# Transformer block with attention, spatial gating and product-key expert retrieval

A Trainium2 kernel in raw Bass, and a series of changes to it. Each change is traced through the code, then its result is given.

The sync engine streams 25 weight blocks through four slots of `ring`, and each slot is refilled only after a semaphore shows that its previous block has been used. The tensor engine forms the modulated input projections, the causal attention, the spatial gate and the output projections in eight PSUM banks, while the vector and scalar engines empty the banks, normalise, apply softmax and save results to SBUF. For each tile and head, a retrieval phase then scores product keys, picks 16 experts, gathers their rows by indirect DMA, takes dot products on the vector engine and accumulates weighted rows on the tensor engine through diagonal matrices. Counting semaphores such as `piece_ready`, `piece_saved`, `gate_saved` and `v_used` order the engines, and `link` makes the vector engine wait for its own previous instruction.

## The inputs

The reference program's inputs, by name, type and shape:

~~~text
x: float32 [1, 256, 1024]
c: float32 [1, 1024]
w_cond: float32 [1, 1024, 6144]
b_cond: float32 [1, 6144]
w_in: float32 [1, 1024, 4608]
w_attn_up: float32 [1, 512, 1024]
w_gmlp_up: float32 [1, 512, 1024]
w_out: float32 [1, 1024, 1024]
sgu_ln_g: float32 [1, 8, 64]
sgu_ln_b: float32 [1, 8, 64]
w_spatial: float32 [1, 8, 128, 128]
b_spatial: float32 [1, 8, 128]
ln1_g: float32 [1, 1024]
ln1_b: float32 [1, 1024]
w_peer_q: float32 [1, 1024, 2048]
peer_sub_keys: float32 [1, 8, 2, 128, 128]
peer_u: float32 [1, 16384, 1024]
peer_v: float32 [1, 16384, 1024]
ln2_g: float32 [1, 1024]
ln2_b: float32 [1, 1024]
~~~

## The kernel

This version passes the check below. Parts that the changes do not touch are left out, as marked.

~~~python
from contextlib import ExitStack
import concourse.bass as bass
from concourse import mybir
F32 = mybir.dt.float32
I32 = mybir.dt.int32
U32 = mybir.dt.uint32
ALU = mybir.AluOpType
ACT = mybir.ActivationFunctionType
AX_X = mybir.AxisListType.X
P = 128
SEQ = 256
D = 1024
TILES = SEQ // P
KC = D // P
HEADS = 8
HD = 64
WIDTH = HEADS * HD
WC = WIDTH // P
BLK = 512
SLOTS = 4
PAIRS = TILES * HEADS
NKEYS = 128
TOPK = 16
GROUP = 8
SHIFT, MASK = 4, TOPK - 1
ALPHA = 2.0 ** 0.25
EPS = 1e-5
LOWEST = -3.0e38
FAR = -1.0e30
STREAM = [("c", 0), ("c", 1), ("c", 2), ("c", 3), ("in", 0), ("in", 1), ("c", 4), ("in", 2), ("c", 5), ("c", 6),
          ("in", 3), ("c", 7), ("in", 4), ("c", 8), ("in", 5), ("c", 9), ("in", 6), ("c", 10), ("in", 7), ("c", 11),
          ("in", 8), ("ua", 0), ("ug", 0), ("o", 0), ("o", 1)]
SLOT = {b: n % SLOTS for n, b in enumerate(STREAM)}
TURN = {b: n // SLOTS for n, b in enumerate(STREAM)}
IN_Q, IN_K, IN_V, IN_GU, IN_GV, IN_GA, IN_GG = 0, 1, 2, 3, 4, 5, 7
PIECES = 18
DVE_ROWS = (1, 3, 5)
PE_ROWS = tuple(e for e in range(GROUP) if e not in DVE_ROWS)
GT1, SH2, SC2, GT2 = range(4)
LN_G, LN_B = 0, 1
UROW, VROW, ROWS = 4, 12, 16
def build(nc, x, c, w_cond, b_cond, w_in, w_attn_up, w_gmlp_up, w_out, sgu_ln_g, sgu_ln_b,
          w_spatial, b_spatial, ln1_g, ln1_b, w_peer_q, peer_sub_keys, peer_u, peer_v, ln2_g, ln2_b, out):
    with ExitStack() as ctx:
        def sb(name, shape, dt=F32):
            return ctx.enter_context(nc.sbuf_tensor(name, shape, dt))
        def sem(name):
            return ctx.enter_context(nc.semaphore(name))
# ... lines 49 to 81 left out
        EARLY = 6
# ... lines 83 to 118 left out
        def row(first, e):
            r = (first + e) % ROWS
            return ring[:, r * D:(r + 1) * D]
        u_ring = [row(UROW, e) for e in range(GROUP)]
        v_ring = [row(VROW, e) for e in range(GROUP)]
        def slot(b):
            return ring[:, SLOT[b] * KC * BLK:(SLOT[b] + 1) * KC * BLK]
        bank = [ctx.enter_context(nc.psum_tensor(f"bank{i}", [P, BLK], F32)) for i in range(8)]
        PIECE_BANKS = (0, 1)
        SCORE_BANKS = (2, 3)
        TURN_BANK, GATE_BANK, ATTN_BANK, COND_BANK = 4, 5, 6, 7
        UP_BANKS = ((0, 1, 4, 5), (4, 5, 2, 3))
        OUT_BANKS = ((2, 3), (4, 5))
        XT_BANKS, HT_BANKS = (2, 3, 4, 5), (6, 7)
        WT_BANKS = (2, 3, 4, 5, 6, 2)
        Q_BANK, QT_BANK = 0, 1
        ACC_BANKS = ((2, 3), (4, 5))
# ... lines 136 to 207 left out
        def hold(engine, turn, s, value):
            engine.wait_ge(s, value)
            engine.sem_inc(turn, 1)
        block = ctx.enter_context(nc.Block())
        @block.sync
        def _(sp):
# ... lines 214 to 218 left out
            up_of = {"ua": w_attn_up[0].rearrange("(k p) n -> p k n", p=P),
                     "ug": w_gmlp_up[0].rearrange("(k p) n -> p k n", p=P)}
            sp.dma_start(x_sb[:], x[0].rearrange("(t p) d -> p t d", p=P)).then_inc(x_in, 16)
            for n, b in enumerate(STREAM):
                kind, i = b
                if n >= SLOTS:
                    old, j = STREAM[n - SLOTS]
                    if old == "c":
                        sp.wait_ge(cacc_ready, j + 1)
                        if j < 4:
                            sp.wait_ge(cond_sum, j + 1)
                    elif old == "in":
                        sp.wait_ge(piece_ready, 2 * j + 2)
                    else:
                        sp.wait_ge(up_ready, KC)
                if kind in up_of:
                    sp.dma_start(slot(b).rearrange("p (k n) -> p k n", k=WC), up_of[kind]).then_inc(w_arrived[SLOT[b]], 16)
                else:
                    dst, src = slot(b).rearrange("p (k n) -> p k n", k=KC), w_of[kind][:, :, i * BLK:(i + 1) * BLK]
                    if b == ("c", 3):
                        sp.dma_start(dst[:, 0:KC // 2, :], src[:, 0:KC // 2, :]).then_inc(c3_first, 16)
                        dst, src = dst[:, KC // 2:KC, :], src[:, KC // 2:KC, :]
                    sp.dma_start(dst, src).then_inc(w_arrived[SLOT[b]], 16)
                if b == ("c", 4):
                    sp.dma_start(cond[:].rearrange("p a n -> p (a n)"),
                                 b_cond[0:1, 2 * D:6 * D].broadcast_to([P, 4 * D])).then_inc(bcond_in[1], 16)
                if b == ("c", 10):
                    sp.dma_start(ln1[:, LN_G, :], ln1_g[0:1, :].broadcast_to([P, D])).then_inc(ln1_in, 16)
                    sp.dma_start(ln1[:, LN_B, :], ln1_b[0:1, :].broadcast_to([P, D])).then_inc(ln1_in, 16)
            wq_of = w_peer_q[0].rearrange("(k p) n -> p k n", p=P)
            for h in range(HEADS):
                if h == 0:
                    sp.wait_ge(attn_ready, HEADS)
                    sp.wait_ge(gate_saved, 2)
                if h >= EARLY:
                    sp.wait_ge(merged, 4 * (h - EARLY + 1))
                sp.dma_start(wpq[:, h * KC * 256:(h + 1) * KC * 256].rearrange("p (k n) -> p k n", k=KC),
                             wq_of[:, :, h * 256:(h + 1) * 256]).then_inc(wpq_in[int(h >= EARLY)], 16)
            sp.wait_ge(cond_sum, 12)
            sp.dma_start(ln2[:, LN_G, :], ln2_g[0:1, :].broadcast_to([P, D])).then_inc(ln2_in, 16)
            sp.dma_start(ln2[:, LN_B, :], ln2_b[0:1, :].broadcast_to([P, D])).then_inc(ln2_in, 16)
            for t in range(TILES):
                for i in range(2):
                    sp.wait_ge(out_ready, 2 * t + i + 1)
                    cols = slice(i * BLK, (i + 1) * BLK)
                    sp.dma_start(out[0, t * P:(t + 1) * P, cols], h_sb[:, t, cols]).then_inc(out_stored, 16)
            sp.wait_ge(out_stored, 16 * 2 * TILES)
        @block.gpsimd
        def _(pool):
# ... lines 268 to 270 left out
            nc.gpsimd.memset(zero_tile[:], 0.0).then_inc(consts, 1)
            nc.gpsimd.iota(iota_i[:, 0:P], pattern=[[1, P]], base=0, channel_multiplier=-1).then_inc(consts, 1)
            nc.gpsimd.iota(iota_i[:, P:3 * P], pattern=[[1, 2 * P]], base=-P, channel_multiplier=-1).then_inc(consts, 1)
            nc.gpsimd.iota(iota_i[:, 3 * P:3 * P + TOPK], pattern=[[1, TOPK]], base=0, channel_multiplier=0).then_inc(consts, 1)
            pool.wait_ge(consts, 7)
            nc.gpsimd.affine_select(out=ident[:], in_=ident[:], compare_op=ALU.not_equal, fill=1.0, base=0,
                                    pattern=[[-1, P]], channel_multiplier=1).then_inc(consts, 1)
            nc.gpsimd.tensor_copy(negdist, iota_i[:, 0:3 * P]).then_inc(consts, 1)
            nc.gpsimd.tensor_copy(iota16[:], iota_i[:, 3 * P:3 * P + TOPK]).then_inc(consts, 1)
            pool.wait_ge(consts, 10)
            nc.gpsimd.affine_select(out=negdist[:, 0:P], in_=negdist[:, 0:P], compare_op=ALU.is_ge, fill=FAR, base=0,
                                    pattern=[[-1, P]], channel_multiplier=1).then_inc(consts, 1)
            nc.gpsimd.affine_select(out=negdist[:, P:3 * P], in_=negdist[:, P:3 * P], compare_op=ALU.is_ge, fill=FAR,
                                    base=P, pattern=[[-1, 2 * P]], channel_multiplier=1).then_inc(consts, 1)
            pool.wait_ge(spat_in, 16)
            nc.gpsimd.affine_select(out=spat_nat, in_=spat_nat, compare_op=ALU.is_ge, fill=0.0, base=0,
                                    pattern=[[0, HEADS], [-1, P]], channel_multiplier=1).then_inc(spat_masked, 1)
            def gather_pair(i, a):
                p = 2 * i + a
                def gather(table, dst, e, k, landed):
                    nc.gpsimd.indirect_dma_start(
                        out=dst[e], out_offset=None, in_=table[0],
                        in_offset=bass.IndirectOffsetOnAxis(ap=idx[:, k:k + 1], axis=0)).then_inc(landed[e], 16)
# ... lines 294 to 308 left out
        def _(act):
# ... lines 310 to 313 left out
            def root(n):
                act.wait_ge(var_ready, n + 1)
                nc.scalar.activation(std[:, n, 0:1], moments[:, n, 1:2], ACT.Sqrt, bias=eps[:]).then_inc(std_ready, 1)
# ... lines 317 to 319 left out
            def save_wT(n):
                act.wait_ge(wT_ready, n + 1)
                dst = spatT[:, 4 * n:4 * n + 4, :] if n < 2 else keysT[:, 4 * n - 8:4 * n - 4, :]
                nc.scalar.activation(dst.rearrange("p g t -> p (g t)"), bank[WT_BANKS[n]][:], ACT.Copy).then_inc(wT_saved, 1)
# ... lines 324 to 337 left out
            def save_h2T(t):
                act.wait_ge(h2T_ready, t + 1)
                for r in range(2):
                    nc.scalar.activation(hT[:, 4 * r:4 * r + 4, t * P:(t + 1) * P],
                                         bank[HT_BANKS[r]][:].rearrange("p (k n) -> p k n", n=P), ACT.Copy).then_inc(h2T_saved, 1)
            def piece(n):
                b, half = n // 2, n % 2
                act.wait_ge(piece_ready, n + 1)
                src = bank[PIECE_BANKS[n % 2]][:]
                two = slice(2 * half, 2 * half + 2)
                if b == IN_Q:
                    ins = nc.scalar.activation(qT[:, two, :].rearrange("p c t -> p (c t)"), src, ACT.Copy, scale=HD ** -0.5)
                elif b == IN_K:
                    ins = nc.scalar.activation(kT[:, two, :].rearrange("p c t -> p (c t)"), src, ACT.Copy)
                elif b == IN_V:
                    ins = nc.scalar.activation(v_sb[:, half, :], src, ACT.Copy)
                elif b == IN_GU:
                    ins = nc.scalar.activation(uT[:, two, :].rearrange("p c t -> p (c t)"), src, ACT.Gelu)
                elif b == IN_GV:
                    ins = nc.scalar.activation(gv[:, half, :], src, ACT.Gelu)
                else:
                    which = int(b >= IN_GG)
                    first = 4 * (b - (IN_GG if which else IN_GA)) + 2 * half
                    ins = nc.scalar.activation(gates_v[:, :, first:first + 2, which, :],
                                               src.rearrange("p (c t n) -> p t c n", c=2, t=TILES), ACT.Tanh, scale=0.5)
                ins.then_inc(piece_saved, 1)
            for n in range(2 * IN_GA):
                piece(n)
# ... lines 366 to 373 left out
            for j in range(HEADS + 2):
                if j < HEADS:
                    for t in range(TILES):
                        act.wait_ge(max_ready, 2 * j + t + 1)
                        cols = slice(0, P) if t == 0 else slice(P, 3 * P)
                        nc.scalar.activation(probs[:, j % 2, cols], probs[:, j % 2, cols], ACT.Exp, bias=amax[:, j, t:t + 1],
                                             accum_out=asum[:, 0, j, t:t + 1]).then_inc(exp_done, 1)
                    piece(2 * IN_GA + j)
                if 1 <= j <= HEADS:
                    act.wait_ge(turned, j)
                    if j >= 3:
                        act.wait_ge(attn_ready, j - 2)
                    nc.scalar.activation(probsT[:, (j - 1) % 2, :], bank[TURN_BANK][:, 0:3 * P], ACT.Copy).then_inc(turned_saved, 1)
                if j >= 3 and j % 2 == 1:
                    m = (j - 3) // 2
                    act.wait_ge(attn_ready, 2 * m + 2)
                    nc.scalar.activation(attnT[:, m, :], bank[ATTN_BANK][:, (m % 2) * SEQ:(m % 2 + 1) * SEQ],
                                         ACT.Copy).then_inc(attn_saved, 1)
            def save_scores(p):
                if not (isinstance(p, int) and p == 0):
                    act.wait_ge(q_ready, p)
                    nc.scalar.activation(q_tok, bank[Q_BANK][:, 0:256], ACT.Copy).then_inc(q_saved, 1)
                act.wait_ge(qT_ready, p + 1)
                nc.scalar.activation(qTs.rearrange("p c t -> p (c t)"), bank[QT_BANK][:, 0:256], ACT.Copy).then_inc(qT_saved, 1)
                act.wait_ge(s_ready, p + 1)
                nc.scalar.activation(sc, bank[QT_BANK][:, 256:512], ACT.Copy).then_inc(s_saved, 1)
            def softmax_exp(p, a):
                act.wait_ge(best_ready, p + 1)
                nc.scalar.activation(expv[:, a, :], best, ACT.Exp, bias=nbest[:, a:a + 1],
                                     accum_out=esum[:, a:a + 1]).then_inc(wexp_done, 1)
            def weigh(i, a, following=True):
                p = 2 * i + a
                if following:
                    save_scores(p + 1)
                for g in range(2):
                    n = 2 * p + g
                    act.wait_ge(dots_done, GROUP * n + 2 * GROUP)
                    nc.scalar.activation(gcol[:, g, :], acol[:, g, :], ACT.Gelu).then_inc(gelu_done, 1)
                    act.wait_ge(wts_ready, n + 1)
                    for e in PE_ROWS if (following, g) == (False, 1) else range(GROUP):
                        if e % 2 == 0:
                            act.wait_ge(v_used, GROUP * n + e + 2)
                        nc.scalar.activation(diag[:, e, :], ident[:], ACT.Copy, scale=wts[:, g, e:e + 1]).then_inc(diag_ready, 1)
                    if g == 0 and following:
# ... lines 418 to 436 left out
        def _(dve):
            steps = [0]
            def link(ins):
                steps[0] += 1
                ins.then_inc(dve_step, 1)
                dve.wait_ge(dve_step, steps[0])
            V = nc.vector
            def variance(n, src):
                for i in range(2):
                    last = V.bn_stats(stats[:, n, i, :], src[:, i * BLK:(i + 1) * BLK])
                    if i == 0:
                        last.then_inc(dve_step, 1)
                        steps[0] += 1
                link(last)
                V.bn_aggr(moments[:, n, :], stats[:, n, :, :].rearrange("p a b -> p (a b)")).then_inc(var_ready, 1)
            def normalise(n, dst, src):
                dve.wait_ge(std_ready, n + 1)
                link(V.reciprocal(std[:, n, 1:2], std[:, n, 0:1]))
                return V.tensor_scalar(dst, src, moments[:, n, 0:1], std[:, n, 1:2], ALU.subtract, ALU.mult)
# ... lines 456 to 464 left out
            def cond_block(n):
                b = ("c", n)
                if n == 3:
                    dve.wait_ge(c3_first, 16)
                else:
                    dve.wait_ge(w_arrived[SLOT[b]], 16 * (TURN[b] + 1))
                if n >= 2:
                    dve.wait_ge(cond_sum, n - 1)
                w = slot(b).rearrange("p (k n) -> p k n", k=KC)
                acc = cacc[:, n % 2, :]
                link(V.tensor_scalar(acc, w[:, 0, :], c_col[:, 2, 0:1], None, ALU.mult))
                last_row = KC - 2 if n < 4 else KC - 1
                for k in range(1, last_row + 1):
                    if n == 3 and k == KC // 2:
                        dve.wait_ge(w_arrived[SLOT[b]], 16)
                    ins = V.scalar_tensor_tensor(out=acc, in0=w[:, k, :], scalar=c_col[:, 2, k:k + 1], in1=acc,
                                                 op0=ALU.mult, op1=ALU.add)
                    if k < last_row:
                        link(ins)
                ins.then_inc(cacc_ready, 1)
            def cond_save(n):
                dve.wait_ge(cond_sum, n + 1)
                row = n // 2 - 2
                part = cond[:, row, (n % 2) * BLK:(n % 2 + 1) * BLK]
                one = 0.0 if row == SH2 else 1.0
                V.scalar_tensor_tensor(out=part, in0=bank[COND_BANK][:], scalar=one, in1=part,
                                       op0=ALU.add, op1=ALU.add).then_inc(cond_saved, 1)
            for n in range(4):
                cond_block(n)
            dve.wait_ge(cond_sum, 4)
            V.tensor_copy(mod1[:, 0, :], bank[COND_BANK][:, 0:KC]).then_inc(mod1_ready, 1)
            V.tensor_scalar(mod1[:, 1, :], bank[COND_BANK][:, KC:2 * KC], 1.0, None, ALU.add).then_inc(mod1_ready, 1)
            dve.wait_ge(mod1_ready, 2)
            dve.wait_ge(xT_ready, 1)
            for r in (1, 3):
                for m in range(2):
                    k = 2 * r + m
                    V.tensor_scalar(hT[:, k, :], bank[XT_BANKS[r]][:, m * SEQ:(m + 1) * SEQ], mod1[:, 1, k:k + 1],
                                    mod1[:, 0, k:k + 1], ALU.mult, ALU.add).then_inc(hT_saved_dve, 1)
            dve.wait_ge(bcond_in[1], 16)
            for n in range(4, 9):
                cond_block(n)
                if n > 4:
                    cond_save(n - 1)
            cond_save(8)
            def wide(v):
                return v.unsqueeze(2).broadcast_to([P, 2 * HEADS, HD])
            sq = scratch.rearrange("p (g n) -> p g n", n=HD)
            dve.wait_ge(piece_saved, 2 * IN_GV + 2)
            link(V.tensor_reduce(gst[:, 0, :], gv_g, AX_X, ALU.add))
            link(V.tensor_scalar(gst[:, 0, :], gst[:, 0, :], 1.0 / HD, None, ALU.mult))
# ... lines 516 to 525 left out
                    link(ins)
            ins.then_inc(vv_ready, 1)
            def save_gate(r):
                dve.wait_ge(gate_ready, r + 1)
                if r == 0:
                    dve.wait_ge(b_spat_in, 32)
                else:
                    dve.wait_ge(gate_saved, r)
                part = uT[:, 2 * r:2 * r + 2, :].rearrange("p c t -> p (c t)")
                gate = scratch[:, 0:BLK]
                link(V.tensor_tensor(gate.rearrange("p (c t n) -> p c t n", c=2, t=TILES),
                                     bank[GATE_BANK][:].rearrange("p (c t n) -> p c t n", c=2, t=TILES),
                                     b_spat[:, 2 * r:2 * r + 2, :].unsqueeze(2).broadcast_to([P, 2, TILES, P]), ALU.add))
                V.tensor_tensor(part, part, gate, ALU.mult).then_inc(gate_saved, 1)
            dve.wait_ge(consts, 12)
            for j in range(HEADS):
                pj = probs[:, j % 2, :]
                if j >= 2:
                    dve.wait_ge(turned, j - 1)
                dve.wait_ge(scores_ready, j + 1)
# ... lines 546 to 552 left out
                for t in range(TILES):
                    cols = slice(0, P) if t == 0 else slice(P, 3 * P)
                    V.tensor_scalar(pj[:, cols], pj[:, cols], asum[:, 1, j, t:t + 1], None, ALU.mult).then_inc(probs_ready, 1)
                if j in (0, 2, 4):
                    cond_block(9 + j // 2)
# ... lines 558 to 562 left out
            def merge(t):
                tmp = scratch[:, 0:BLK]
                for r in range(KC // 2):
                    n = (KC // 2) * t + r
                    dve.wait_ge(up_ready, n + 1)
                    if n:
                        dve.wait_ge(merged, n)
                    g0 = (t * KC + 2 * r) * 2 * P
                    link(V.scalar_tensor_tensor(out=tmp, in0=gates[:, g0:g0 + BLK], scalar=1.0, in1=bank[UP_BANKS[t][r]][:],
                                                op0=ALU.add, op1=ALU.mult))
                    halves = tmp.rearrange("p (k a n) -> p k a n", k=2, a=2)
                    V.tensor_tensor(hT[:, 2 * r:2 * r + 2, t * P:(t + 1) * P], halves[:, :, 0, :], halves[:, :, 1, :],
                                    ALU.add).then_inc(merged, 1)
            dve.wait_ge(piece_saved, PIECES)
            merge(0)
            def residual(n, t, banks, gate, halve, dst, ready, counts, base=None):
                for i in range(2):
                    cols = slice(i * BLK, (i + 1) * BLK)
                    dve.wait_ge(ready, counts[i])
                    link(V.scalar_tensor_tensor(out=dst[:, cols], in0=bank[banks[i]][:], scalar=halve,
                                                in1=cond[:, gate, cols], op0=ALU.mult, op1=ALU.mult))
                    if base is None:
                        link(V.scalar_tensor_tensor(out=dst[:, cols], in0=x_sb[:, t, cols], scalar=ALPHA,
                                                    in1=dst[:, cols], op0=ALU.mult, op1=ALU.add))
                    else:
                        link(V.tensor_tensor(dst[:, cols], dst[:, cols], base[:, cols], ALU.add))
                    link(V.bn_stats(stats[:, n, i, :], dst[:, cols]))
                V.bn_aggr(moments[:, n, :], stats[:, n, :, :].rearrange("p a b -> p (a b)")).then_inc(var_ready, 1)
            def scale_shift(n, dst, src, g, b):
                dve.wait_ge(var_ready, n + 1)
                link(V.scalar_tensor_tensor(out=src, in0=src, scalar=moments[:, n, 0:1], in1=g,
                                            op0=ALU.subtract, op1=ALU.mult))
                dve.wait_ge(std_ready, n + 1)
                link(V.reciprocal(std[:, n, 1:2], std[:, n, 0:1]))
                for i in range(2):
                    cols = slice(i * BLK, (i + 1) * BLK)
                    yield V.scalar_tensor_tensor(out=dst[:, cols], in0=src[:, cols], scalar=std[:, n, 1:2], in1=b[:, cols],
                                                 op0=ALU.mult, op1=ALU.add)
            TOPK_STEPS = 23
            class Steps:
                def __init__(self, p, n):
                    self.p, self.n = p, n
                def __call__(self, *many):
                    for ins in many:
                        self.n += 1
                        ins.then_inc(topk_step, 1)
                    hold(dve, dve_turn, topk_step, self.p * TOPK_STEPS + self.n)
            HALF_STEPS = 11
# ... lines 611 to 625 left out
            def topk_sums(p, a):
# ... lines 627 to 648 left out
                V.scalar_tensor_tensor(out=idx[:, a * TOPK:(a + 1) * TOPK], in0=sel[:, 0:TOPK], scalar=float(NKEYS),
                                       in1=sel[:, TOPK:2 * TOPK], op0=ALU.mult, op1=ALU.add).then_inc(idx_ready, 1)
            def weights(p, a, g):
                if g == 0:
                    dve.wait_ge(wexp_done, p + 1)
                    V.reciprocal(rsum[:, a:a + 1], esum[:, a:a + 1]).then_inc(rsum_ready, 1)
                dve.wait_ge(rsum_ready, p + 1)
                dve.wait_ge(gelu_done, 2 * p + g + 1)
                V.scalar_tensor_tensor(out=wts[:, g, :], in0=gcol[:, g, :], scalar=rsum[:, a:a + 1],
                                       in1=expv[:, a, g * GROUP:(g + 1) * GROUP], op0=ALU.mult, op1=ALU.mult).then_inc(wts_ready, 1)
            def dots(i, a, t, following=True):
                p = 2 * i + a
                for g in range(2):
                    for e in range(GROUP):
                        dve.wait_ge(u_in[e], 16 * (2 * p + g + 1))
                        V.tensor_tensor_reduce(u_ring[e], u_ring[e], h_sb[:, t, :], 1.0, 0.0, ALU.mult, ALU.add,
                                               acol[:, g, e:e + 1]).then_inc(dots_done, 1)
                    if g == 0 and following:
                        topk_halves(p + 1)
                    weights(p, a, g)
                    if g == 0 and following:
                        topk_sums(p + 1, 1 - a)
            def norm_and_modulate(t):
                n = 2 + 2 * t
                ht, xt = h_sb[:, t, :], x_sb[:, t, :]
                residual(n, t, OUT_BANKS[t], GT1, 0.5, ht, o_ready, (2 * t + 1, 2 * t + 2))
                for i, half in enumerate(scale_shift(n, xt, ht, ln1[:, LN_G, :], ln1[:, LN_B, :])):
                    link(half)
                    link(V.bn_stats(stats[:, n + 1, i, :], xt[:, i * BLK:(i + 1) * BLK]))
                V.bn_aggr(moments[:, n + 1, :], stats[:, n + 1, :, :].rearrange("p a b -> p (a b)")).then_inc(var_ready, 1)
                dve.wait_ge(var_ready, n + 2)
                link(V.scalar_tensor_tensor(out=ht, in0=xt, scalar=moments[:, n + 1, 0:1], in1=cond[:, SC2, :],
                                            op0=ALU.subtract, op1=ALU.mult))
                dve.wait_ge(std_ready, n + 2)
                link(V.reciprocal(std[:, n + 1, 1:2], std[:, n + 1, 0:1]))
                for i in range(2):
                    cols = slice(i * BLK, (i + 1) * BLK)
                    V.scalar_tensor_tensor(out=ht[:, cols], in0=ht[:, cols], scalar=std[:, n + 1, 1:2],
                                           in1=cond[:, SH2, cols], op0=ALU.mult, op1=ALU.add).then_inc(h2_ready, 1)
            def own_rows():
                n, t = 2 * PAIRS - 1, TILES - 1
                base = u_ring[0]
                dve.wait_ge(wts_ready, n + 1)
                dve.wait_ge(dots_done, GROUP * (n + 2))
                for e in DVE_ROWS:
                    dve.wait_ge(v_in[e], 16 * (n + 1))
# ... lines 695 to 698 left out
                                                    op0=ALU.mult, op1=ALU.add))
                link(V.tensor_tensor(base, base, cond[:, GT2, :], ALU.mult))
                link(V.scalar_tensor_tensor(out=base, in0=x_sb[:, t, :], scalar=ALPHA, in1=base, op0=ALU.mult, op1=ALU.add))
                return base
            def finish(t, base=None):
                n, ht = 6 + t, h_sb[:, t, :]
                if t == 0:
                    residual(n, t, ACC_BANKS[t], GT2, 1.0, ht, v_used, 2 * (GROUP + HEADS * TOPK,))
                else:
                    residual(n, t, ACC_BANKS[t], GT2, 1.0, ht, acc_ready, (1, 2), base)
                for half in scale_shift(n, ht, ht, ln2[:, LN_G, :], ln2[:, LN_B, :]):
                    half.then_inc(out_ready, 1)
            dve.wait_ge(ln1_in, 32)
            dve.wait_ge(cond_saved, 8)
            norm_and_modulate(0)
            dve.wait_ge(h2_ready, 2)
# ... lines 715 to 734 left out
        def _(pe):
            T = nc.tensor
# ... lines 737 to 742 left out
            last.then_inc(xT_ready, 1)
            pe.wait_ge(bcond_in[0], 16)
            T.matmul(bank[COND_BANK][:, 0:2 * KC], b1, ident[0:2 * KC, 0:2 * KC], start=True, stop=False, skip_group_check=True)
            def cond_columns(n):
# ... lines 747 to 759 left out
            for n in range(4):
                cond_columns(n)
            def cond_total(n):
                pe.wait_ge(cacc_ready, n + 1)
                if n > 4:
                    pe.wait_ge(cond_saved, n - 4)
                T.matmul(bank[COND_BANK][:], ones[:], cacc[:, n % 2, :], start=True, stop=True).then_inc(cond_sum, 1)
            def turn_weights(n):
                if n == 5:
                    pe.wait_ge(wT_saved, 1)
                for g in range(4):
                    src = spat_nat[:, 4 * n + g, :] if n < 2 else keys_nat[:, 4 * n - 8 + g, :]
                    last = T.transpose(bank[WT_BANKS[n]][:, g * P:(g + 1) * P], src, ident[:])
                last.then_inc(wT_ready, 1)
            def arrived(b):
                pe.wait_ge(w_arrived[SLOT[b]], 16 * (TURN[b] + 1))
            def piece(n):
                b, half = n // 2, n % 2
                w = slot(("in", b)).rearrange("p (k n) -> p k n", k=KC)
                if half == 0:
                    arrived(("in", b))
                if n >= 2:
                    pe.wait_ge(piece_saved, n - 1)
                dst = bank[PIECE_BANKS[n % 2]]
                if b in (IN_V, IN_GV):
                    for k in range(KC):
                        last = T.matmul(dst[:], hT[:, k, half * P:(half + 1) * P], w[:, k, :], start=(k == 0), stop=(k == KC - 1))
                else:
                    for m in range(2):
                        col = (2 * half + m) * P
                        for i, k in enumerate(HT_ORDER):
                            if (n, m) == (0, 0):
                                pe.wait_ge(hT_saved_dve if k // 2 % 2 else hT_saved_act, i // 2 + 1)
                            last = T.matmul(dst[:, m * SEQ:(m + 1) * SEQ], w[:, k, col:col + P], hT[:, k, :],
                                            start=(i == 0), stop=(i == KC - 1))
                last.then_inc(piece_ready, 1)
            HT_ORDER = (0, 2, 1, 3, 4, 6, 5, 7)
            for b in range(IN_GA):
                piece(2 * b)
                piece(2 * b + 1)
                if b == 1:
                    pe.wait_ge(spat_masked, 1)
                    turn_weights(0)
                    turn_weights(1)
                if b == 2:
                    pe.wait_ge(keys_in, 16)
                    for n in range(2, 6):
                        turn_weights(n)
                cond_total(4 + b)
            def scores(j):
                rows = slice(HD * (j % 2), HD * (j % 2) + HD)
                if j == 0:
                    pe.wait_ge(wT_saved, 6)
                if j >= 2:
                    pe.wait_ge(max_ready, 2 * j - 2)
                dst = bank[SCORE_BANKS[j % 2]]
                T.matmul(dst[:, 0:P], qT[rows, j // 2, 0:P], kT[rows, j // 2, 0:P], start=True, stop=True)
                T.matmul(dst[:, P:3 * P], qT[rows, j // 2, P:SEQ], kT[rows, j // 2, :], start=True, stop=True).then_inc(scores_ready, 1)
            def turn(j):
                pe.wait_ge(probs_ready, 2 * j + 2)
                if j:
                    pe.wait_ge(turned_saved, j)
                for m in range(3):
                    last = T.transpose(bank[TURN_BANK][:, m * P:(m + 1) * P], probs[:, j % 2, m * P:(m + 1) * P], ident[:])
                last.then_inc(turned, 1)
            def attend(j):
                pe.wait_ge(turned_saved, j + 1)
                if j % 2 == 0 and j >= 2:
                    pe.wait_ge(attn_saved, j // 2)
                rows = slice(HD * (j % 2), HD * (j % 2) + HD)
                col = (j // 2 % 2) * SEQ
                dst = bank[ATTN_BANK]
                vh = [v_sb[:, t, j * HD:(j + 1) * HD] for t in range(TILES)]
                pt = probsT[:, j % 2, :]
                T.matmul(dst[rows, col:col + P], vh[0], pt[:, 0:P], start=True, stop=True)
                T.matmul(dst[rows, col + P:col + SEQ], vh[0], pt[:, P:2 * P], start=True, stop=False)
                T.matmul(dst[rows, col + P:col + SEQ], vh[1], pt[:, 2 * P:3 * P], start=False, stop=True).then_inc(attn_ready, 1)
            def spatial(r):
                if r == 0:
                    pe.wait_ge(vv_ready, 1)
                else:
                    pe.wait_ge(gate_saved, r)
                for g in range(4 * r, 4 * r + 4):
                    rows = slice(HD * (g % 2), HD * (g % 2) + HD)
                    for t in range(TILES):
                        col = (g // 2 % 2) * SEQ + t * P
                        dst = bank[GATE_BANK][rows, col:col + P]
                        last = T.matmul(dst, gv[:, t, g * HD:(g + 1) * HD], spatT[:, g, :], start=True, stop=True)
                last.then_inc(gate_ready, 1)
            for j in range(HEADS + 2):
                if j < HEADS:
                    scores(j)
                    piece(2 * IN_GA + j)
                if 1 <= j <= HEADS:
                    turn(j - 1)
                if j >= 2:
                    attend(j - 2)
                if j in (2, 4, 6):
                    cond_total(8 + j // 2)
                if j in (4, 6):
                    spatial(j // 2 - 2)
            ups = [(slot((kind, 0)).rearrange("p (k n) -> p k n", k=WC), src) for kind, src in (("ua", attnT), ("ug", uT))]
            def up(t):
                for r in range(KC // 2):
                    if t == 1 and r == 2:
                        pe.wait_ge(var_ready, 3)
                    for k2 in range(2):
                        n = 2 * r + k2
                        for m, (w, src) in enumerate(ups):
                            for k in range(WC):
                                last = T.matmul(bank[UP_BANKS[t][r]][:, (2 * k2 + m) * P:(2 * k2 + m + 1) * P],
                                                w[:, k, n * P:(n + 1) * P], src[:, k, t * P:(t + 1) * P],
                                                start=(k == 0), stop=(k == WC - 1))
                    last.then_inc(up_ready, 1)
            def project(t):
                for m in range(2):
                    arrived(("o", m))
                    w = slot(("o", m)).rearrange("p (k n) -> p k n", k=KC)
                    for k in range(KC):
                        if m == 0 and k % 2 == 0:
                            pe.wait_ge(merged, KC // 2 * t + k // 2 + 1)
                        last = T.matmul(bank[OUT_BANKS[t][m]][:], hT[:, k, t * P:(t + 1) * P], w[:, k, :],
                                        start=(k == 0), stop=(k == KC - 1))
                    last.then_inc(o_ready, 1)
            def transpose_h(t):
                for k in range(KC):
                    if k % (KC // 2) == 0:
                        pe.wait_ge(h2_ready, 2 * t + k // (KC // 2) + 1)
                    last = T.transpose(bank[HT_BANKS[k // 4]][:, k % 4 * P:(k % 4 + 1) * P], h_sb[:, t, k * P:(k + 1) * P], ident[:])
                last.then_inc(h2T_ready, 1)
            def retrieve(p, t):
                h = p - HEADS * t
                if isinstance(p, int) and p == 0:
                    for m in range(2):
                        for k in range(KC):
                            last = T.matmul(bank[QT_BANK][:, m * P:(m + 1) * P], wpq[:, k * 256 + m * P:k * 256 + (m + 1) * P],
                                            hT[:, k, t * P:(t + 1) * P], start=(k == 0), stop=(k == KC - 1))
                else:
                    for k in range(KC):
                        last = T.matmul(bank[Q_BANK][:, 0:256], hT[:, k, t * P:(t + 1) * P],
                                        wpq[:, bass.ds((h * KC + k) * 256, 256)], start=(k == 0), stop=(k == KC - 1))
                    last.then_inc(q_ready, 1)
                    pe.wait_ge(q_saved, p)
                    for m in range(2):
                        last = T.transpose(bank[QT_BANK][:, m * P:(m + 1) * P], q_tok[:, m * P:(m + 1) * P], ident[:])
                last.then_inc(qT_ready, 1)
                pe.wait_ge(qT_saved, p + 1)
                for m in range(2):
                    last = T.matmul(bank[QT_BANK][:, (2 + m) * P:(3 + m) * P], qTs[:, m, :],
                                    keysT[:].rearrange("p m n -> p (m n)")[:, bass.ds((2 * h + m) * NKEYS, NKEYS)],
                                    start=True, stop=True)
                last.then_inc(s_ready, 1)
            def clear(t):
                for m in range(2):
                    last = T.matmul(bank[ACC_BANKS[t][m]][:, 0:BLK], zeros, h_sb[:, t, m * BLK:(m + 1) * BLK], start=True,
                                    stop=False, skip_group_check=True)
                return last
            def add_rows(i, a, t, following=None):
                p = 2 * i + a
                if following is not None:
                    pe.wait_ge(s_saved, p + 1)
                    retrieve(p + 1, following)
                for g in range(2):
                    n = 2 * p + g
                    rows = PE_ROWS if (following, g) == (None, 1) else range(GROUP)
                    for i, e in enumerate(rows):
                        pe.wait_ge(v_in[e], 16 * (n + 1))
                        pe.wait_ge(diag_ready, GROUP * n + i + 1)
                        end = isinstance(p, int) and p % HEADS == HEADS - 1 and (g, i) == (1, len(rows) - 1)
                        for m in range(2):
                            last = T.matmul(bank[ACC_BANKS[t][m]][:], diag[:, e, :], v_ring[e][:, m * BLK:(m + 1) * BLK],
                                            start=False, stop=end, skip_group_check=True)
                            if end and following is None:
                                last.then_inc(acc_ready, 1)
                        if not (end and following is None):
                            last.then_inc(v_used, 1)
            zeros = zero_tile[:]
            arrived(("ua", 0))
            arrived(("ug", 0))
            pe.wait_ge(gate_saved, 2)
            pe.wait_ge(attn_saved, WC)
            pe.wait_ge(piece_saved, PIECES)
            up(0)
            project(0)
            up(1)
            transpose_h(0)
            pe.wait_ge(h2T_saved, 2)
            pe.wait_ge(wpq_in[0], 16 * EARLY)
            retrieve(0, 0)
            project(1)
            clear(0).then_inc(v_used, GROUP)
            add_rows(0, 0, 0, following=0)
            add_rows(0, 1, 0, following=0)
            transpose_h(1)
            clear(1)
            pe.wait_ge(wpq_in[1], 16 * (HEADS - EARLY))
            with pe.Fori(1, HEADS // 2 - 1) as i:
                add_rows(i, 0, 0, following=0)
# ... lines 958 to 966 left out
_INS = ['x', 'c', 'w_cond', 'b_cond', 'w_in', 'w_attn_up', 'w_gmlp_up', 'w_out', 'sgu_ln_g', 'sgu_ln_b',
        'w_spatial', 'b_spatial', 'ln1_g', 'ln1_b', 'w_peer_q', 'peer_sub_keys', 'peer_u', 'peer_v', 'ln2_g', 'ln2_b']
def kernel(**inputs):
# ... lines 970 to 975 left out
    for name in _INS:
        a = _np.ascontiguousarray(inputs[name])
        arrays[f"in_{name}_dram"] = a
        args.append(nc.dram_tensor(f"in_{name}_dram", a.shape, _mybir.dt.from_np(a.dtype), kind="ExternalInput").ap())
    out = nc.dram_tensor("out_0_dram", (1, SEQ, D), F32, kind="ExternalOutput").ap()
# ... lines 981 to 984 left out
~~~

## The check

Each version is built for the chip and then run in the instruction-level simulator with its race detector on. The run must end, and the outputs must be finite and agree with the reference within bounds. A version can fail by a data race (a PSUM bank conflict among them), a semaphore race, a deadlock, NaN or inf, wrong values, a read of memory that it has not written, or a refusal by the build. The simulator fills memory that was never written with NaN and refuses most reads of bytes that still belong to an earlier tile.

## Change 1, to the kernel above

~~~diff
--- before.py
+++ after.py
@@ -501,7 +501,6 @@
                     k = 2 * r + m
                     V.tensor_scalar(hT[:, k, :], bank[XT_BANKS[r]][:, m * SEQ:(m + 1) * SEQ], mod1[:, 1, k:k + 1],
                                     mod1[:, 0, k:k + 1], ALU.mult, ALU.add).then_inc(hT_saved_dve, 1)
-            dve.wait_ge(bcond_in[1], 16)
             for n in range(4, 9):
                 cond_block(n)
                 if n > 4:
@@ -773,7 +772,7 @@
                 last.then_inc(wT_ready, 1)
             def arrived(b):
                 pe.wait_ge(w_arrived[SLOT[b]], 16 * (TURN[b] + 1))
-            def piece(n):
+            def piece(n, parts=(0, 1)):
                 b, half = n // 2, n % 2
                 w = slot(("in", b)).rearrange("p (k n) -> p k n", k=KC)
                 if half == 0:
~~~

The change removes the vector engine's wait on `bcond_in[1]` before the blocks from 4 to 8 and gives the tensor engine's `piece` a `parts` argument that its body does not read. Two things are to be checked: whether the `b_cond` transfer into `cond` has landed before `cond_save(4)` reads and writes it, and whether every call of `piece` still issues the same matmuls and waits.

The sync engine issues `("c", 4)`, then the `cond` transfer, then `("in", 2)`, then `("c", 5)`. On the vector engine `cond_save(4)` runs in the trip `n == 5`, behind `cond_block(5)`. That block waits for `16 * (TURN[b] + 1)`; `("c", 5)` is entry 8, so slot 0, turn 2, value 48. The next load of slot 0, `("in", 4)`, is held until `cacc_ready` is 6, which `cond_block(5)` itself raises, so the 48 consists of entries 0, 4 and 8 alone.

Each of the two transfers has outermost size 128 on both sides, so it runs on 16 engines. The DMA page of the Trainium skill says that an engine's semaphore increment lands only after every earlier write from that engine. At 48, all 16 engines have therefore landed their share of `cond`, before `cond_save(4)` touches it.

The calls `piece(2 * b)`, `piece(2 * b + 1)` and `piece(2 * IN_GA + j)` pass one argument, and the body still loops `for m in range(2)`. Each call keeps its waits, its matmuls and its single `piece_ready` increment, 18 in all.

Verdict: it passes the check.

Result: the version passed the check.

## Change 2, to the kernel above

~~~diff
--- before.py
+++ after.py
@@ -536,7 +536,8 @@
                 link(V.tensor_tensor(gate.rearrange("p (c t n) -> p c t n", c=2, t=TILES),
                                      bank[GATE_BANK][:].rearrange("p (c t n) -> p c t n", c=2, t=TILES),
                                      b_spat[:, 2 * r:2 * r + 2, :].unsqueeze(2).broadcast_to([P, 2, TILES, P]), ALU.add))
-                V.tensor_tensor(part, part, gate, ALU.mult).then_inc(gate_saved, 1)
+                link(V.tensor_tensor(part, part, gate, ALU.mult))
+                V.sem_inc(gate_saved, 1)
             dve.wait_ge(consts, 12)
             for j in range(HEADS):
                 pj = probs[:, j % 2, :]
~~~

The change puts the final multiply of `save_gate` through `link` and raises `gate_saved` with a separate `V.sem_inc` instead of on the multiply itself. Two things are to be checked: whether `gate_saved` rises only after the multiply has written `uT` and read `scratch`, and whether the added `dve_step` increment keeps `steps[0]` equal to the value later `link` waits need.

`link` attaches `ins.then_inc(dve_step, 1)` to the multiply and then issues `dve.wait_ge(dve_step, steps[0])`; `V.sem_inc(gate_saved, 1)` stands behind that wait in the same stream. The PSUM page of the Trainium skill says that an increment attached to an engine instruction fires on completion, while a sequencer instruction alone waits only for dispatch. Here the sequencer's increment is held by the attached one, so `gate_saved` rises after `uT` is written and `scratch` is read.

Each call still raises `gate_saved` once: 1 serves `save_gate(1)` and `spatial(1)`, 2 serves the sync engine and the tensor engine's wait before `up(0)`. `GATE_BANK` was read by the add, which an earlier `link` had already finished.

For `dve_step`, every `link` adds one to `steps[0]` and one to the semaphore, and `variance` adds one to each for its first `bn_stats`. The new `link` adds one to both sides again, so later thresholds equal the increments issued. Its wait needs only instructions already issued ahead of it, so it is always met.

Verdict: it passes the check.

Result: the version passed the check.

## Change 3, to the kernel above

~~~diff
--- before.py
+++ after.py
@@ -384,6 +384,8 @@
                     if j >= 3:
                         act.wait_ge(attn_ready, j - 2)
                     nc.scalar.activation(probsT[:, (j - 1) % 2, :], bank[TURN_BANK][:, 0:3 * P], ACT.Copy).then_inc(turned_saved, 1)
+                if j == HEADS:
+                    piece(PIECES - 1)
                 if j >= 3 and j % 2 == 1:
                     m = (j - 3) // 2
                     act.wait_ge(attn_ready, 2 * m + 2)
@@ -484,6 +486,8 @@
                 ins.then_inc(cacc_ready, 1)
             def cond_save(n):
                 dve.wait_ge(cond_sum, n + 1)
+                if n == 4:
+                    dve.wait_ge(bcond_in[1], 16)
                 row = n // 2 - 2
                 part = cond[:, row, (n % 2) * BLK:(n % 2 + 1) * BLK]
                 one = 0.0 if row == SH2 else 1.0
~~~

The change adds a scalar-engine call `piece(PIECES - 1)` at `j == HEADS`, beside the existing call for that piece, and a `bcond_in[1]` wait in `cond_save(4)`. Two things are to be checked: whether the second read of `PIECE_BANKS[1]` and write of `gates_v` stay ordered against `retrieve` and `merge` with `piece_saved` one higher, and whether the added wait can always be met.

Piece 17 goes to bank 1. After it, the tensor engine's loop writes only bank 4 in `turn` and bank 6 in `attend`, so at `j == HEADS` bank 1 still holds the same values and the second save writes equal bytes. The next writers of bank 1 are `up(0)` at `r == 1` and then `retrieve(0, 0)`, both behind `pe.wait_ge(attn_saved, WC)`. The fourth `attn_saved` comes from the scalar engine at `j == 9`, after the second save, and the Trainium skill's PSUM page makes that queue strict FIFO.

`merge(0)` may pass `piece_saved` 18 early, yet each read of `gates` follows `dve.wait_ge(up_ready, n + 1)`, which `up(0)` raises behind that same `attn_saved` wait. The count of 19 satisfies every `wait_ge`; the largest printed threshold is `PIECES`, 18.

In `cond_save(4)`, `bcond_in[1]` is compared with 16. The vector engine has already waited for exactly that value before `for n in range(4, 9):`, so the added wait is already met.

Verdict: it passes the check.

Result: the version passed the check.

## Change 4, on top of change 3

~~~diff
--- before.py
+++ after.py
@@ -378,7 +378,8 @@
                         cols = slice(0, P) if t == 0 else slice(P, 3 * P)
                         nc.scalar.activation(probs[:, j % 2, cols], probs[:, j % 2, cols], ACT.Exp, bias=amax[:, j, t:t + 1],
                                              accum_out=asum[:, 0, j, t:t + 1]).then_inc(exp_done, 1)
-                    piece(2 * IN_GA + j)
+                    if j < HEADS - 1:
+                        piece(2 * IN_GA + j)
                 if 1 <= j <= HEADS:
                     act.wait_ge(turned, j)
                     if j >= 3:
@@ -505,7 +506,6 @@
                     k = 2 * r + m
                     V.tensor_scalar(hT[:, k, :], bank[XT_BANKS[r]][:, m * SEQ:(m + 1) * SEQ], mod1[:, 1, k:k + 1],
                                     mod1[:, 0, k:k + 1], ALU.mult, ALU.add).then_inc(hT_saved_dve, 1)
-            dve.wait_ge(bcond_in[1], 16)
             for n in range(4, 9):
                 cond_block(n)
                 if n > 4:
@@ -777,12 +777,12 @@
                 last.then_inc(wT_ready, 1)
             def arrived(b):
                 pe.wait_ge(w_arrived[SLOT[b]], 16 * (TURN[b] + 1))
-            def piece(n):
+            def piece(n, parts=(0, 1)):
                 b, half = n // 2, n % 2
                 w = slot(("in", b)).rearrange("p (k n) -> p k n", k=KC)
                 if half == 0:
                     arrived(("in", b))
-                if n >= 2:
+                if n >= 2 and 0 in parts:
                     pe.wait_ge(piece_saved, n - 1)
                 dst = bank[PIECE_BANKS[n % 2]]
                 if b in (IN_V, IN_GV):
@@ -809,7 +809,9 @@
                     pe.wait_ge(keys_in, 16)
                     for n in range(2, 6):
                         turn_weights(n)
-                cond_total(4 + b)
+                if b:
+                    cond_total(3 + b)
+            cond_total(3 + IN_GA)
             def scores(j):
                 rows = slice(HD * (j % 2), HD * (j % 2) + HD)
                 if j == 0:
@@ -853,28 +855,38 @@
             for j in range(HEADS + 2):
                 if j < HEADS:
                     scores(j)
-                    piece(2 * IN_GA + j)
+                    piece(2 * IN_GA + j, parts=(0,) if j == HEADS - 1 else (0, 1))
                 if 1 <= j <= HEADS:
                     turn(j - 1)
                 if j >= 2:
                     attend(j - 2)
+                if j == HEADS:
+                    piece(PIECES - 1, parts=(1,))
                 if j in (2, 4, 6):
                     cond_total(8 + j // 2)
                 if j in (4, 6):
                     spatial(j // 2 - 2)
             ups = [(slot((kind, 0)).rearrange("p (k n) -> p k n", k=WC), src) for kind, src in (("ua", attnT), ("ug", uT))]
-            def up(t):
-                for r in range(KC // 2):
-                    if t == 1 and r == 2:
-                        pe.wait_ge(var_ready, 3)
-                    for k2 in range(2):
-                        n = 2 * r + k2
-                        for m, (w, src) in enumerate(ups):
-                            for k in range(WC):
-                                last = T.matmul(bank[UP_BANKS[t][r]][:, (2 * k2 + m) * P:(2 * k2 + m + 1) * P],
-                                                w[:, k, n * P:(n + 1) * P], src[:, k, t * P:(t + 1) * P],
-                                                start=(k == 0), stop=(k == WC - 1))
-                    last.then_inc(up_ready, 1)
+            def up(t, groups):
+                for group in groups:
+                    r, k2, m = group // 4, group // 2 % 2, 1 - group % 2
+                    if group % 4 == 0 and t == 0 and r < 2:
+                        pe.wait_ge(piece_saved, PIECES - 1 + r)
+                    if group % 4 == 0 and t == 1:
+                        if r < 2:
+                            pe.wait_ge(merged, KC // 2)
+                        elif r == 2:
+                            pe.wait_ge(var_ready, 3)
+                    w, src = ups[m]
+                    n = 2 * r + k2
+                    for k in range(WC):
+                        if (t, group, k) == (0, 1, WC - 1):
+                            pe.wait_ge(attn_saved, WC)
+                        last = T.matmul(bank[UP_BANKS[t][r]][:, (2 * k2 + m) * P:(2 * k2 + m + 1) * P],
+                                        w[:, k, n * P:(n + 1) * P], src[:, k, t * P:(t + 1) * P],
+                                        start=(k == 0), stop=(k == WC - 1))
+                    if group % 4 == 3:
+                        last.then_inc(up_ready, 1)
             def project(t):
                 for m in range(2):
                     arrived(("o", m))
@@ -891,7 +903,7 @@
                         pe.wait_ge(h2_ready, 2 * t + k // (KC // 2) + 1)
                     last = T.transpose(bank[HT_BANKS[k // 4]][:, k % 4 * P:(k % 4 + 1) * P], h_sb[:, t, k * P:(k + 1) * P], ident[:])
                 last.then_inc(h2T_ready, 1)
-            def retrieve(p, t):
+            def retrieve(p, t, filler=None):
                 h = p - HEADS * t
                 if isinstance(p, int) and p == 0:
                     for m in range(2):
@@ -907,6 +919,8 @@
                     for m in range(2):
                         last = T.transpose(bank[QT_BANK][:, m * P:(m + 1) * P], q_tok[:, m * P:(m + 1) * P], ident[:])
                 last.then_inc(qT_ready, 1)
+                if filler is not None:
+                    filler()
                 pe.wait_ge(qT_saved, p + 1)
                 for m in range(2):
                     last = T.matmul(bank[QT_BANK][:, (2 + m) * P:(3 + m) * P], qTs[:, m, :],
@@ -941,15 +955,15 @@
             arrived(("ua", 0))
             arrived(("ug", 0))
             pe.wait_ge(gate_saved, 2)
-            pe.wait_ge(attn_saved, WC)
-            pe.wait_ge(piece_saved, PIECES)
-            up(0)
+            pe.wait_ge(attn_saved, WC - 1)
+            up(0, range(16))
             project(0)
-            up(1)
+            up(1, range(14))
             transpose_h(0)
+            up(1, [14])
             pe.wait_ge(h2T_saved, 2)
             pe.wait_ge(wpq_in[0], 16 * EARLY)
-            retrieve(0, 0)
+            retrieve(0, 0, filler=lambda: up(1, [15]))
             project(1)
             clear(0).then_inc(v_used, GROUP)
             add_rows(0, 0, 0, following=0)
~~~

The change moves the last `piece` save later, calls the tensor engine's last `piece` twice with different `parts`, shifts `cond_total`, drops a duplicate `bcond_in[1]` wait and splits `up` into groups. Two things are to be checked: whether `piece_ready` reaches `PIECES` only after the last access to `PIECE_BANKS[1]` and the weight slot by `piece`, and whether each `up` group's waits cover its bank and sources.

Piece 17 is now called at `j == 7` with `parts=(0,)` and at `j == 8` with `parts=(1,)`. In the body only the `piece_saved` wait looks at `parts`; the loop is still `for m in range(2)`, and `last.then_inc(piece_ready, 1)` is unconditional. The first call therefore issues all 16 matmuls and brings `piece_ready` to 18, and the second issues the 16 again.

`("in", 8)` is entry 20 and `("o", 1)` entry 24, both in slot 0. The sync engine loads the latter after `sp.wait_ge(piece_ready, 2 * j + 2)`, which is 18, so the first call releases it. The second call has `half == 1` and skips `arrived`; the tensor engine has waited for 96 on that slot's semaphore, while this load raises it to 112. The first repeated matmul reads `w` from the slot with nothing ordering it against the load.

That call also skips `piece_saved` and rewrites bank 1 while the scalar engine may read it, but a matmul reads its weights before it writes a bank. The `up` groups' waits cover their banks and sources. The slot is a data race.

Verdict: it fails with a data race.

Result: the version failed with a data race.

~~~text
RaceCondition: Single-core race (core 0)
READ(ring) without proper synchronization with prior op WRITE(ring) that updates w_arrived0 to 112, but this READ only waited on w_arrived0 >= 96. The prior op is SDMA packets on HWDGE queue of SP (qSPDynamicHW) engines 0,1,2,3,4,5,6,7,8,9,10,11,12,13,14,15 (#29 on engine 0).
Prior Instruction I-106 :  SP DMACopy wait:S[piece_ready]>=18 out=[dt.float32@ring_set:[[16384, 128], [512, 8], [1, 512]]] in=[dt.float32@in_w_out_dram_set+512:[[1024, 128], [131072, 8], [1, 512]]] queue=qSPDynamicHW mode=Copy oob_is_err=True cce_op=AluOpType.bypass single_packet=False ant_dge_precooked=True  update:S[w_arrived0]+=16
[cut]
~~~
